# A change to a kernel

A Trainium2 kernel in raw Bass. Each change is traced through the code before it is run; then its result is given, and at the end why.

## The inputs

From the reference program:

~~~python
D_MODEL = 2048
BATCH = 1
SEQ = 256
DEPTH = 1
DEC_BATCH = 8
DEC_SEQ = 16
PAST_LEN = 128
CHUNK = 64
Q_BLOCK = 128
SPARSE_Q_BLOCK = CHUNK
MLA_HEADS = D_MODEL // 256
MLA_NOPE = 128
MLA_ROPE = 64
MLA_V = 128
KV_LORA = 512
DSA_HEADS = D_MODEL // 256
DSA_HEAD_DIM = 128
IDX_HEADS = 16
IDX_DIM = 64
TOPK_MAX = 256
N_BUCKETS = 32
MAX_DISTANCE = 128
ROPE_THETA = 10000.0
EPS = 1e-6
WIDTH_A = MLA_HEADS * MLA_V
WIDTH_B = DSA_HEADS * DSA_HEAD_DIM
MIX_WIDTH = WIDTH_A + WIDTH_B
IN_SPLITS = (MLA_HEADS * (MLA_NOPE + MLA_ROPE), KV_LORA, MLA_ROPE, WIDTH_A,
             WIDTH_B, WIDTH_B, WIDTH_B, IDX_HEADS * IDX_DIM, IDX_DIM, IDX_HEADS, WIDTH_B)
IN_WIDTH = sum(IN_SPLITS)
kernel_name = "hybrid_mla_dsa_streaming_step"
_drawn_inputs = setup_inputs
def setup_inputs(seed: int = 0) -> dict:
    key = jax.random.key(seed)
    ks = jax.random.split(key, 24)
    nrm = lambda k, shape, s=1.0: jax.random.normal(k, shape, jnp.float32) * s
    return {
        "x_prompt": nrm(ks[0], (BATCH, SEQ, D_MODEL)),
        "x_sample": nrm(ks[1], (DEC_BATCH, DEC_SEQ, D_MODEL)),
        "cache_mla_ckv": nrm(ks[2], (DEPTH, DEC_BATCH, PAST_LEN, KV_LORA)),
        "cache_mla_krope": nrm(ks[3], (DEPTH, DEC_BATCH, PAST_LEN, MLA_ROPE)),
        "cache_dsa_k": nrm(ks[4], (DEPTH, DEC_BATCH, PAST_LEN, DSA_HEADS, DSA_HEAD_DIM)),
        "cache_dsa_v": nrm(ks[5], (DEPTH, DEC_BATCH, PAST_LEN, DSA_HEADS, DSA_HEAD_DIM)),
        "cache_idx_k": nrm(ks[6], (DEPTH, DEC_BATCH, PAST_LEN, IDX_DIM)),
        "c_prompt": nrm(ks[7], (BATCH, D_MODEL)),
        "c_sample": nrm(ks[8], (DEC_BATCH, D_MODEL)),
        "w_ada": nrm(ks[9], (DEPTH, D_MODEL, 3 * D_MODEL), 0.5 * D_MODEL ** -0.5),
        "b_ada": nrm(ks[10], (DEPTH, 3 * D_MODEL), 0.02),
        "ln_gain": 1.0 + nrm(ks[11], (DEPTH, D_MODEL), 0.02),
        "w_in": nrm(ks[12], (DEPTH, D_MODEL, IN_WIDTH), D_MODEL ** -0.5),
        "mla_kv_gain": 1.0 + nrm(ks[13], (DEPTH, KV_LORA), 0.02),
        "w_uk": nrm(ks[14], (DEPTH, MLA_HEADS, MLA_NOPE, KV_LORA), KV_LORA ** -0.5),
        "w_uv": nrm(ks[15], (DEPTH, MLA_HEADS, MLA_V, KV_LORA), KV_LORA ** -0.5),
        "rel_bias": nrm(ks[16], (N_BUCKETS, DSA_HEADS), 0.5),
        "out_gain_a": 1.0 + nrm(ks[17], (DEPTH, WIDTH_A), 0.02),
        "out_gain_b": 1.0 + nrm(ks[18], (DEPTH, WIDTH_B), 0.02),
        "w_out": nrm(ks[19], (DEPTH, MIX_WIDTH, D_MODEL), MIX_WIDTH ** -0.5),
        "final_gain": 1.0 + nrm(ks[20], (D_MODEL,), 0.02),
    }
def setup_inputs(seed=0):
    import zlib
    import numpy as np
    out = dict(_drawn_inputs(seed))
    spreads = {}
    factors = {'mla_kv_gain': 7.98,
     'out_gain_a': 156.158,
     'out_gain_b': 162.162,
     'final_gain': 23.331,
     'cache_mla_ckv': 8.0,
     'cache_mla_krope': 8.0}
    for name, (base, spread) in spreads.items():
        noise = np.random.default_rng([zlib.crc32(name.encode()), seed]).standard_normal(out[name].shape)
        drawn = base * np.exp(spread * noise) if base else spread * noise
        out[name] = __import__('jax').numpy.asarray(drawn.astype(out[name].dtype))
    for name, factor in factors.items():
        out[name] = (out[name] * factor).astype(out[name].dtype)
    return out
~~~

## The kernel

This version passes the check below. Parts that the changes do not touch are left out, as marked.

~~~python
from contextlib import ExitStack
import numpy as np
import concourse.bass as bass
from concourse import mybir
F32 = mybir.dt.float32
F32R = mybir.dt.float32r
ALU = mybir.AluOpType
ACT = mybir.ActivationFunctionType
AX = mybir.AxisListType
P = 128
D = 2048
KT = D // P
NT = 3
TOK = NT * P
SEQ, DB, DS, PAST = 256, 8, 16, 128
HEADS, HD, ROPE, LORA = 8, 128, 64, 512
CB = LORA // P
IH, IE = 16, 64
NKEY = PAST + DS
# ... lines 20 to 38 left out
def chunks():
# ... lines 40 to 44 left out
    for kind in ("qi", "qb", "gb"):
# ... lines 46 to 49 left out
CHUNKS = chunks()
CHUNK_OF = {ch[:2]: c for c, ch in enumerate(CHUNKS)}
def units():
# ... lines 53 to 67 left out
    for n, u in enumerate(dense):
        out.append(u)
        if CHUNKS[u[0]][0] in ("qi", "qb") and u[1] % 2:
# ... lines 71 to 74 left out
UNITS = units()
FIRST_UNIT = {ch[:2]: UNITS.index((c, 0)) for c, ch in enumerate(CHUNKS)}
def rings():
    slots, before, counts, last = [], [], [0, 0], {}
    for u, (c, _) in enumerate(UNITS):
# ... lines 80 to 92 left out
        at = order.index(u)
# ... lines 94 to 98 left out
SPLIT_UNITS = [u for u, (c, _) in enumerate(UNITS) if CHUNKS[c][0] not in WHOLE]
SPLIT_OF = {u: n for n, u in enumerate(SPLIT_UNITS)}
W3_UNITS = [UNITS.index((CHUNK_OF["wo", 3], k)) for k in range(KT // 2)]
GB3_UNITS = [UNITS.index((CHUNK_OF["gb", 3], k)) for k in range(KT // 4)]
LAST_UNIT = {ch[:2]: UNITS.index((c, KT // ch[2] - 1)) for c, ch in enumerate(CHUNKS)}
# ... lines 104 to 107 left out
def banks():
    out, before, ring = [], [], 0
    for kind, j, _, nb in CHUNKS:
# ... lines 111 to 124 left out
            if kind != "kb" or j:
                ring += nb
        before.append([sum(x.count(b) for x in out) for b in mine])
        out.append(mine)
    return out, before
BANKS, BEFORE = banks()
STEP_BANKS = {
# ... lines 132 to 138 stand in the diff
ROUNDS += [(0, 3 * n, 3) for n in range(2)] + [(0, 6, 2)]
def plan():
    rows = [[] for _ in UNITS]
    def put(u, *steps):
        rows[u] += steps
    def run(u, kind, n, stride=1):
        for i in range(n):
# ... lines 146 to 152 left out
    for q in range(4):
        u = LAST_UNIT["ada", q]
# ... lines 155 to 157 left out
    u = LAST_UNIT["ada", 3]
# ... lines 159 to 164 left out
    u = LAST_UNIT["ckv", 0] + 1
    put(u, ("ckn", 0))
    run(u + 1, "ckT", NT)
    u = LAST_UNIT["m1", 0] + 1
    put(u, ("rk", 0))
    run(u + 1, "kiT", NT)
# ... lines 171 to 174 left out
    for h in range(HEADS + 1):
        if h < HEADS:
            put(max(u + h - 4, LAST_UNIT["m1", 0] + 5), ("ld_uk", h))
# ... lines 178 to 181 left out
    u = max(u + HEADS + 5, LAST_UNIT["qn", 3] + 1)
# ... lines 183 to 208 left out
    assert u < LAST_UNIT["qi", 0]
    run(u, "osq", 8)
    put(u + 8, ("ysq", 0))
    run(u + 6, "kic", 2)
    u = max(u + 9, LAST_UNIT["ga", 3] + 2)
    for i in range(8):
        put(max(u + i - 3, u - 1), ("ld_g", i))
# ... lines 216 to 228 stand in the diff
    put(u + 2 * len(ROUNDS) + 2, ("comb", 0))
    put(u - 7, ("ld_k", 0), ("ld_k", 1))
    put(u + 1, ("kl", 0))
    put(u + 2, ("kl", 1), ("ld_k", 2))
    put(u + 4, ("kl", 2))
    u = max(u + 2 * len(ROUNDS) + 3, LAST_UNIT["gate", 1])
# ... lines 235 to 251 left out
    for h in range(HEADS + 2):
        for kind, lag in (("dp", 0), ("dt", 1), ("dv", 2)):
# ... lines 254 to 260 left out
    for i in range(8):
        v = max(u + 2 + i // 2, LAST_UNIT["gb", i // 2] + (6 if i >= 6 else 2))
# ... lines 263 to 273 left out
def uses():
    count, table = {"S": 0, "T": 0, "O": 0}, {}
    for row in PLAN:
        for kind, i in row:
            for bank in STEP_BANKS.get(kind, ""):
                if kind == "iacc" and i:
                    table[kind, i, bank] = table[kind, i - 1, bank]
                    continue
                table[kind, i, bank] = count[bank]
# ... lines 283 to 292 stand in the diff
    for i in range(1, 8):
        large = np.where(n * n >= 64 * 2 ** i, 8 + i, large)
    return np.where(rel > 0, 16, 0) + np.where(n < 8, n, large)
def constants():
    eye = np.eye(P, dtype=np.float32)
    pos = np.concatenate([np.arange(SEQ), PAST + np.arange(P) % DS]).astype(np.float32)
    freqs = np.power(np.float32(10000.0), -np.arange(32, dtype=np.float32) / np.float32(32))
# ... lines 300 to 314 left out
def program(nc, i, o, ctx):
# ... lines 316 to 331 left out
    comb = fixed("comb", [P, DB, NKEY])
# ... lines 333 to 339 left out
    hankel_s = fixed("hankel_s", [P, NKEY])
    wis = fixed("wis", [P, NT, IH])
# ... lines 342 to 345 left out
    def at(name, kib, shape, dt=F32):
        off = u0 + int(kib * 1024)
        assert off + 4 * int(np.prod(shape[1:])) <= 229344, name
        return nc.alloc_sbuf_tensor_at(name, shape, dt, offset=off)
# ... lines 350 to 368 left out
    kid = at("kid", 77.5, [P, NT, 2, IE])
# ... lines 370 to 376 left out
    kiT = at("kiT", 44.5, [P, TOK])
# ... lines 378 to 386 left out
    krcT = at("krcT", 28, [P, DB, NKEY])
# ... lines 388 to 390 left out
    ckvcT = at("ckvcT", 62, [P, 2, CB, NKEY])
    wsel = at("wsel", 0, [P, DB, 2, P])
    kic = at("kic", 8, [P, DB, 2, IE])
    kicT = at("kicT", 28, [P, DB, NKEY])
    q_iT = at("q_iT", 16, [P, HEADS, SEQ])
    q_isT = at("q_isT", 24, [P, DB, HEADS, DS])
    idx = at("idx", 33, [P, NT, SEQ])
# ... lines 398 to 404 stand in the diff
    rstd_y = at("rstd_y", 65, [P, TOK])
    gl = at("gl", 66.5, [P, GL, TOK])
    gl_b = at("gl_b", 62, [P, 8, TOK])
    def gate_slot(n):
        return (gl[:, n % GL, :], f"gl_in{n % GL}", 16 * (n // GL + 1)) if n < 8 else (gl_b[:, n - 8, :], f"gl_b_in{n - 8}", 16)
    osqs = [osq, at("osq_b", 42, [P, 2, TOK])]
# ... lines 411 to 419 left out
    kcT = at("kcT", 28, [P, HEADS, NKEY])
# ... lines 421 to 434 left out
    bank = {n: nc.alloc_psum_tensor(f"bank{n}", [P, 512], F32) for n in "STO"}
# ... lines 436 to 438 left out
    nsel_d = nc.dram_tensor("mask_scratch", [P, NKEY], F32).ap()
# ... lines 440 to 443 left out
    def sem(name):
        if name not in sems:
            sems[name] = ctx.enter_context(nc.semaphore(name))
        return sems[name]
# ... lines 448 to 450 left out
    full = {b: sem(f"bank_{b}_full") for b in "STO"}
    free = {b: sem(f"bank_{b}_free") for b in "STO"}
# ... lines 453 to 460 left out
    def unit_view(t, slot, kind, per):
        n = unit_cols(kind)
        return t[:, slot, 0:per * n].rearrange("p (k n) -> p k n", n=n)
# ... lines 464 to 467 left out
    def unit_sources(kind, j, k0, k1):
        ks = slice(k0, k1)
# ... lines 470 to 481 left out
        c0, w = {"ckv": (CKV0, 512), "kb": (KB0, 512), "vb": (VB0, 512), "ga": (GA0, 256), "qi": (QI0, 256),
                 "gb": (GB0, 256), "qb": (QB0, 256)}[kind]
        return [(0, w, w_in[:, ks, c0 + j * w:c0 + (j + 1) * w])]
    parts = [{"m0": 3, "m1": 3, "qn": 2, "ada": 2}.get(CHUNKS[c][0], 1) for c, _ in UNITS]
# ... lines 486 to 500 left out
    def filled(eng, kind, n, b=None):
        b = b or STEP_BANKS[kind][-1]
        eng.wait_ge(full[b], USES[kind, n, b] + 1)
    def emptied(eng, kind, n, b=None):
        b = b or STEP_BANKS[kind][-1]
        eng.wait_ge(free[b], USES[kind, n, b] + 1)
    def moved(eng, kind, j):
        c = CHUNK_OF[kind, j]
        for b, before in zip(BANKS[c], BEFORE[c]):
            eng.wait_ge(proj_free[b], before + 1)
# ... lines 511 to 518 left out
    def _(sp):
# ... lines 520 to 524 left out
        for u in LOADS:
            c, k = UNITS[u]
            kind, j, per, _ = CHUNKS[c]
# ... lines 528 to 546 left out
    def _(pool):
# ... lines 548 to 722 left out
    def _(act):
        chain = sem("act_chain")
        links = [0]
        def link(ins):
            links[0] += 1
            ins.then_inc(chain, 1)
            act.wait_ge(chain, links[0])
        def copy(out, in_, scale=1.0, func=ACT.Copy, **kw):
            return nc.scalar.activation(out, in_, func, scale=scale, **kw)
        def split(u):
            c, k = UNITS[u]
            kind, j, per = CHUNKS[c][:3]
# ... lines 735 to 744 left out
        def evict(c, u):
            kind, j, per, nb = CHUNKS[c][:4]
# ... lines 747 to 817 left out
        def kiT_(t):
# ... lines 819 to 824 left out
            copy(kiT[:, P * t:P * (t + 1)], bank["S"][:, P:2 * P]).then_inc(free["S"], 1)
# ... lines 826 to 829 left out
        def qrsT_(n):
            for g, b in enumerate("TO"):
# ... lines 832 to 840 left out
        def expo(e, parts, src=None):
            for p0, w, s0 in parts:
                ins = nc.scalar.activation(probs[:, e, p0:p0 + w], probs[:, e, p0:p0 + w] if src is None else src,
# ... lines 844 to 851 left out
        def dp(h_):
            prompt_exp(h_, "dp")
# ... lines 854 to 867 left out
        def sample_exp(kind, b):
            act.wait_ge(sem(kind + "_max"), b + 1)
            e = b % 2
            expo(e, [(0, NKEY, 0)], bank["S"][:, 0:NKEY]).then_inc(free["S"], 1)
        def ss(b):
            sample_exp("ss", b)
        def ds(b):
            act.wait_ge(sem("ds_max"), b + 1)
            expo(b % 2, [(0, NKEY, 0)]).then_inc(sem("ds_exp"), 1)
# ... lines 877 to 892 left out
        def osq_(n):
            src = o_aT if n < 8 else o_bT
            if n == 0:
                emptied(act, "oa", 1)
            if n >= 8:
                emptied(act, "dv", n - 8)
            if n == 8:
                emptied(act, "dsn", 1)
# ... lines 901 to 914 left out
                act.wait_ge(unit_used, GB3_UNITS[n // 4] + 1)
            act.wait_ge(sem("y_done"), n + 1)
            src = o_aT if n < 8 else o_bT
            copy(hT_hi[:, n, :], src[:, n % 8, :]).then_inc(sem("hT_hi_ready"), 1)
        def kic_(n):
            filled(act, "kic", n, "T")
# ... lines 921 to 936 stand in the diff
                 bank["T"][:].rearrange("p (h s) -> p h s", s=P)).then_inc(free["T"], 1)
        def ks(b):
            filled(act, "ks", b, "T")
            if b:
                filled(act, "ds", b - 1)
            copy(kcT[:, 0:4, 0:P], bank["T"][:].rearrange("p (h s) -> p h s", s=P)).then_inc(free["T"], 1)
        steps = {"gains": gains, "bias": bias, "xsq": xsq, "xr": xr, "h": h, "ckn": ckn, "ckT": ckT,
                 "kiT": kiT_,
                 "qrT": qrT_, "qrsT": qrsT_, "vm": vm_, "mp": mp, "mt": mt, "krc": krc_, "st": st, "ss": ss, "sp": sp,
                 "osq": osq_, "ysq": ysq, "y": y, "yh": yh, "kic": kic_, "ip": ip, "is": is_, "kl": kl, "dp": dp,
# ... lines 947 to 957 left out
        copy(cs[:, :, 0], bank["S"][:, P:P + KT], func=ACT.Silu).then_inc(sem("cs_ready"), 1)
# ... lines 959 to 961 left out
        for u, (c, k) in enumerate(UNITS):
# ... lines 963 to 987 left out
    def _(dve):
        chain = sem("dve_chain")
        links = [0]
        def link(ins):
            links[0] += 1
            ins.then_inc(chain, 1)
            dve.wait_ge(chain, links[0])
        V = nc.vector
        def split(u):
            c, k = UNITS[u]
            kind, j, per = CHUNKS[c][:3]
# ... lines 999 to 1002 left out
            w = per * unit_cols(kind)
            V.tensor_tensor(w_lo[:, SLOT[u], 0:w], raw_of(u)[:, 0:w], high(u)[:, 0:w].bitcast(F32),
                            ALU.subtract).then_inc(lo_ready, 1)
        def xsq(t):
            dve.wait_ge(sem(f"x_in{t}"), 16)
            half = x_sb[:, t, D // 2:D]
            link(V.tensor_tensor_reduce(sqx[:, 1, :], half, half, 1.0, 0.0, ALU.mult, ALU.add,
                                        stat[:, 2 * t + 1:2 * t + 2]))
        def xr(_):
            dve.wait_ge(sem("xsq"), NT)
            sums = stat[:, 0:6].rearrange("p (t g) -> p t g", g=2)
            link(V.tensor_reduce(stat[:, 8:11], sums, AX.X, ALU.add))
            V.tensor_scalar(stat[:, 8:11], stat[:, 8:11], 1.0 / D, EPS, ALU.mult, ALU.add).then_inc(sem("xms"), 1)
            dve.wait_ge(sem("xrms"), 1)
            link(V.reciprocal(stat[:, 12:15], stat[:, 12:15]))
            for t in range(NT):
                V.tensor_scalar(xdiag[:, t, :], eye[:], stat[:, 12 + t:13 + t], None,
                                ALU.mult).then_inc(sem("xs_ready"), 1)
        def rb(n):
            filled(dve, "rb", n)
            V.tensor_copy(rbc[:], bank["S"][:, 0:TOK]).then_inc(free["S"], 1)
        def turned(kind, n, b, i):
            t, g = i % NT, i // NT
            emptied(dve, "rb", 0)
            filled(dve, kind, n)
            V.tensor_tensor(xsT[:, 4 * g:4 * g + 4, P * t:P * (t + 1)], bank[b][:].rearrange("p (k q) -> p k q", q=P),
                            rbc[:, P * t:P * (t + 1)].unsqueeze(1).broadcast_to([P, 4, P]),
                            ALU.mult).then_inc(free[b], 1)
# ... lines 1031 to 1038 left out
        def modT_(n):
# ... lines 1040 to 1044 left out
                ins = V.tensor_tensor(part[:, a], bank["O"][:, P * a:P * (a + 1)].rearrange("p (k j) -> p k j", j=32)[:, :, 0:9],
                                      b_cols[:, a].unsqueeze(2).broadcast_to([P, MQ, 9]), ALU.add)
            ins.then_inc(free["O"], 1)
            emptied(dve, "modT", n)
            V.scalar_tensor_tensor(out=part[:, 1], in0=part[:, 1], scalar=1.0, in1=gcol[:, MQ * n:MQ * (n + 1)]
                                   .unsqueeze(2).broadcast_to([P, MQ, 9]), op0=ALU.add,
                                   op1=ALU.mult).then_inc(sem("mod_ready"), 1)
# ... lines 1052 to 1067 left out
        def ckn(_):
            dve.wait_ge(sem("csq"), NT)
            V.tensor_scalar(stat[:, 20:23], stat[:, 16:19], 1.0 / LORA, EPS, ALU.mult, ALU.add).then_inc(sem("cms"), 1)
# ... lines 1071 to 1073 left out
            for t in range(NT):
                V.scalar_tensor_tensor(out=ckvn[:, t, :], in0=ckvn[:, t, :], scalar=stat[:, 24 + t:25 + t],
                                       in1=kvg[:], op0=ALU.mult, op1=ALU.mult).then_inc(sem("ckvn_ready"), 1)
# ... lines 1077 to 1089 left out
        def rk(_):
# ... lines 1091 to 1101 left out
            V.tensor_scalar(wis[:], misc[:, :, 128:144], IDX_SCALE, None, ALU.mult).then_inc(sem("rk_ready"), 1)
# ... lines 1103 to 1108 left out
            V.tensor_copy(wukT[:, h_ % 2], bank["T"][:].rearrange("p (k n) -> p k n", n=HD)).then_inc(free["T"], 1)
        def kn(h_):
            filled(dve, "kn", h_, "O")
            V.tensor_copy(knT[:, h_, :], bank["O"][:, 0:SEQ]).then_inc(free["O"], 1)
        def prompt_max(kind, h_, mask, between=None):
# ... lines 1114 to 1116 left out
                ins = V.tensor_tensor_reduce(probs[:, e, p0:p0 + w], bank["S"][:, p0:p0 + w], mask(p0, w), 1.0,
                                             -BIG, ALU.add, ALU.max, stat[:, 40 + 2 * e + s0:41 + 2 * e + s0])
            ins.then_inc(free["S"], 1)
            dve.wait_ge(free["S"], USES[kind, h_, "S"] + 1)
            V.tensor_scalar(stat[:, 32 + 2 * e:34 + 2 * e], stat[:, 40 + 2 * e:42 + 2 * e], -1.0, None,
                            ALU.mult).then_inc(sem(kind + "_max"), 1)
# ... lines 1123 to 1132 left out
        def masked_bias(h_):
            if h_ < HEADS:
                link(V.tensor_tensor(corner[:, h_ % 2, :], hankel[:, h_, P:SEQ], nsel[:, 0, 0:P], ALU.add))
                link(V.tensor_tensor(hankel[:, h_, :], hankel[:, h_, :], nsel[:, 1, :], ALU.add))
        def dp(h_):
# ... lines 1138 to 1141 left out
            prompt_max("dp", h_, lambda p0, w: corner[:, h_ % 2, :] if p0 == 0 else hankel[:, h_, :], masked_bias)
        def comb_(_):
            dve.wait_ge(sem("comb_in"), 16 * HEADS)
            dve.wait_ge(sem("hankel_s_in"), 16 * HEADS)
            link(V.tensor_tensor(comb[:], comb[:], hankel_s[:].unsqueeze(1).broadcast_to([P, DB, NKEY]), ALU.add))
        def mv(h_):
            filled(dve, "mv", h_, "O")
            V.tensor_copy(o_aT[:, h_, 0:SEQ], bank["O"][:, 0:SEQ]).then_inc(free["O"], 1)
        def dv(h_):
            filled(dve, "dv", h_, "O")
            V.tensor_copy(o_bT[:, h_, 0:SEQ], bank["O"][:, 0:SEQ]).then_inc(free["O"], 1)
# ... lines 1153 to 1156 left out
        def krc_(n):
            if n == 0:
                V.memset(krcT[ROPE:P].rearrange("p b s -> p (b s)"), 0.0)
                V.memset(probsT[:, :, P:2 * P], 0.0)
                V.tensor_copy(krcT[0:ROPE, :, P:NKEY],
                              krT[0][0:ROPE, SEQ:TOK].rearrange("p (b t) -> p b t", t=DS)).then_inc(sem("krc_new"), 1)
        def st(b):
# ... lines 1164 to 1167 left out
            V.tensor_copy(ckvcT[:, b % 2, :, P:NKEY],
                          ckvT[:, :, SEQ + DS * b:SEQ + DS * (b + 1)]).then_inc(sem("st_new"), 1)
        def sample_max(kind, b):
            filled(dve, kind, b, "S")
            e = b % 2
            if kind == "ss":
                V.tensor_reduce(stat[:, 32 + 2 * e:33 + 2 * e], bank["S"][:, 0:NKEY], AX.X, ALU.max,
                                negate=True).then_inc(sem("ss_max"), 1)
                dve.wait_ge(free["S"], USES["ss", b, "S"] + 1)
            else:
                V.tensor_tensor_reduce(probs[:, e, 0:NKEY], bank["S"][:, 0:NKEY], comb[:, b, :], 1.0, -BIG, ALU.add,
                                       ALU.max, stat[:, 40 + 2 * e:41 + 2 * e]).then_inc(free["S"], 1)
                dve.wait_ge(free["S"], USES["ds", b, "S"] + 1)
                V.tensor_scalar(stat[:, 32 + 2 * e:33 + 2 * e], stat[:, 40 + 2 * e:41 + 2 * e], -1.0, None,
                                ALU.mult).then_inc(sem("ds_max"), 1)
                dve.wait_ge(sem("ds_exp"), b + 1)
            link(V.reciprocal(stat[:, 44 + 2 * e:45 + 2 * e], stat[:, 36 + 2 * e:37 + 2 * e]))
            scale = stat[:, 44 + 2 * e:45 + 2 * e]
            if kind == "ss":
                V.tensor_scalar(probs[:, e, 0:NKEY], probs[:, e, 0:NKEY], scale, None,
                                ALU.mult).then_inc(sem("ss_probs"), 1)
            else:
                V.tensor_scalar(probs[:, e, 0:P], probs[:, e, 0:P], scale, None, ALU.mult)
                V.tensor_scalar(znew[:, b, DS * b:DS * (b + 1)], probs[:, e, P:NKEY], scale, None,
                                ALU.mult).then_inc(sem("ds_probs"), 1)
# ... lines 1193 to 1198 left out
            V.tensor_copy(qlT[:, :, b, :], bank["O"][:].rearrange("p (k q) -> p k q", k=CB)).then_inc(free["O"], 1)
# ... lines 1200 to 1203 left out
        def osq_(n):
            dve.wait_ge(sem("osq_ready"), n + 1)
            if n % 8:
                sq, total = osqs[n // 8], ysums[n // 8]
                V.tensor_tensor(total[:], sq[:, 0, :] if n % 8 == 1 else total[:], sq[:, n % 2, :], ALU.add).then_inc(sem("sq_summed"), 1)
                dve.wait_ge(sem("sq_summed"), 7 * (n // 8) + n % 8)
        def ysq(g):
            emptied(dve, "ysq", g)
            link(V.reciprocal(rstds[g][:], rstds[g][:]))
        def y(n):
            src = o_aT if n < 8 else o_bT
            blk = src[:, n % 8, :]
            link(V.scalar_tensor_tensor(out=blk, in0=blk, scalar=gcol[:, KT + n:KT + n + 1], in1=rstds[n // 8][:],
                                        op0=ALU.mult, op1=ALU.mult))
            dve.wait_ge(sem("gl_silu"), n + 1)
            V.tensor_tensor(blk, blk, gate_slot(n)[0], ALU.mult).then_inc(sem("y_done"), 1)
        def wsel_(_):
            dve.wait_ge(sem("wsel_zero"), 1)
            dve.wait_ge(sem("wcol_in"), 16 * HEADS)
            for b in range(DB):
                for a in range(2):
                    ins = V.tensor_scalar(wsel[:, b, a, DS * b:DS * (b + 1)], diag[:], wcol[:, b, a:a + 1], None,
                                          ALU.mult)
            ins.then_inc(sem("wsel_ready"), 1)
        def kic_(n):
            if n == 0:
                V.tensor_copy(kicT[:, :, P:NKEY],
                              kiT[:, SEQ:TOK].rearrange("p (b t) -> p b t", t=DS)).then_inc(sem("kic_new"), 1)
        def ip(n):
# ... lines 1233 to 1246 stand in the diff
            if b == DB - 1:
                filled(dve, "iacc", b, "O")
                link(V.memset(idx[:, 2, NKEY:NKEY + PAD_S], BIG))
                V.tensor_copy(idx[:, 2, 0:NKEY], bank["O"][:, 0:NKEY]).then_inc(free["O"], 1)
                emptied(dve, "iacc", b)
        def tk(n):
            t, r0, nr = ROUNDS[n]
            w = {0: P, 1: SEQ, 2: NKEY + PAD_S}[t]
            total = (TOPK_P if t < 2 else TOPK_S + PAD_S) // 8
            for r in range(r0, r0 + nr):
                src, dst = (idx, work) if r % 2 == 0 else (work, idx)
                link(V.max(mx8[:], src[:, t, 0:w]))
                link(V.match_replace(dst[:, t, 0:w], mx8[:], src[:, t, 0:w], TAKEN))
            if r0 + nr == total:
                V.tensor_scalar(nsel[:, t, 0:w], dst[:, t, 0:w], -2.0e38, NEG, ALU.is_ge,
                                ALU.mult).then_inc(sem("nsel_ready"), 1)
        def kl(t):
            filled(dve, "kl", t, "O")
            V.tensor_copy(kT[:, 4:8, P * t:P * (t + 1)],
                          bank["O"][:].rearrange("p (h s) -> p h s", s=P)).then_inc(free["O"], 1)
# ... lines 1267 to 1273 stand in the diff
            else:
                filled(dve, "ds", b - 1)
            for hh in range(HEADS):
                V.tensor_copy(qbd[:, hh, DS * (hh % 2):DS * (hh % 2 + 1)], q_bT[:, hh, SEQ + DS * b:SEQ + DS * (b + 1)])
            V.tensor_copy(kcT[:, :, P:NKEY], kT[:, :, SEQ + DS * b:SEQ + DS * (b + 1)]).then_inc(sem("ks_new"), 1)
            filled(dve, "ks", b, "O")
            V.tensor_copy(kcT[:, 4:8, 0:P], bank["O"][:].rearrange("p (h s) -> p h s", s=P)).then_inc(free["O"], 1)
# ... lines 1281 to 1287 left out
        def dsn(n):
            emptied(dve, "dsoT", DB - 1)
            filled(dve, "dsn", n)
            out = o_bT[:, 4 * n:4 * n + 4, SEQ:TOK]
            V.tensor_tensor(out, out, bank["O"][:].rearrange("p (h q) -> p h q", q=P), ALU.add).then_inc(free["O"], 1)
        steps = {"h": h, "hl": hl, "dsn": dsn, "xsq": xsq, "xr": xr, "rb": rb, "xT": xT, "xS": xS, "uvT": uvT, "modT": modT_, "ckn": ckn, "rk": rk, "rq": rq,
                 "ukT": ukT,
                 "kn": kn, "mp": mp, "dp": dp, "mv": mv, "dv": dv, "ql": ql, "krc": krc_, "st": st, "ss": ss, "ds": ds,
                 "so": so, "oa": oa, "osq": osq_, "ysq": ysq, "y": y, "wsel": wsel_, "kic": kic_, "ip": ip,
                 "iacc": iacc,
                 "tk": tk, "comb": comb_, "kl": kl, "ks": ks, "dsoT": dsoT}
        link(V.memset(stat[:], 0.0))
        V.memset(stat[:, 62:63], EPS).then_inc(sem("stat_set"), 1)
        V.memset(cs[:], 0.0).then_inc(sem("cs_zero"), 1)
        def last_norm(t):
# ... lines 1303 to 1306 left out
            V.scalar_tensor_tensor(out=res[:, t, 1536:D], in0=res[:, t, 1536:D], scalar=rstd, in1=fgain[:, 1536:D],
                                   op0=ALU.mult, op1=ALU.mult)
            V.tensor_scalar(res[:, t, D // 2:1536], res[:, t, D // 2:1536], rstd, None,
                            ALU.mult).then_inc(sem("y_hi"), 1)
        for u in range(LEAD):
            split(u)
        for u, (c, k) in enumerate(UNITS):
# ... lines 1314 to 1316 left out
            if last_unit(u) and kind == "gate":
                dve.wait_ge(unit_used, u + 1)
                dve.wait_ge(sem("gate_b_in"), 64)
                V.tensor_tensor(modA[:, j, :], ps[4][:, 0:256], modA[:, j, :], ALU.add).then_inc(proj_free[4], 1)
# ... lines 1321 to 1325 left out
            if kind == "wo":
                cols = slice(512 * j, 512 * (j + 1))
# ... lines 1328 to 1331 left out
                for t, b in enumerate(BANKS[c]):
# ... lines 1333 to 1336 left out
                    V.tensor_tensor(gtmp[:, t, :], ps[b][:], gateB[:, t // 2, cols],
                                    ALU.mult).then_inc(proj_free[b], 1)
                    dve.wait_ge(proj_free[b], BEFORE[c][t] + 1)
                    V.tensor_tensor(res[:, t, cols], res[:, t, cols], gtmp[:, t, :],
                                    ALU.add).then_inc(sem("res_ready"), 1)
# ... lines 1342 to 1345 left out
                for t in range(NT):
                    dve.wait_ge(sem("fsq"), NT * j + t + 1)
                    ins = V.tensor_tensor(res[:, t, cols], res[:, t, cols], fgain[:, cols], ALU.mult)
                link(ins)
                if j == 2:
                    link(V.tensor_reduce(stat[:, 52:55], ssq_y[:, :, 0:3], AX.X, ALU.add))
                    V.tensor_scalar(stat[:, 52:55], stat[:, 52:55], 1.0 / D, EPS, ALU.mult,
                                    ALU.add).then_inc(sem("fms"), 1)
    @block.tensor
    def _(pe):
        mm, tr = nc.tensor.matmul, nc.tensor.transpose
        def take(kind, n, b):
            if USES[kind, n, b]:
                pe.wait_ge(free[b], USES[kind, n, b])
            return bank[b]
        def products(u):
            c, k = UNITS[u]
            kind, j, per, nb = CHUNKS[c]
            if kind not in WHOLE:
                pe.wait_ge(lo_ready, SPLIT_OF[u] + 1)
                hi_ = high(u)[:, 0:per * unit_cols(kind)].rearrange("p (k n) -> p k n", k=per)
                lo_ = unit_view(w_lo, SLOT[u], kind, per)
# ... lines 1368 to 1380 left out
            if (kind, j) in (("kb", 0), ("ga", 0), ("ga", 1)) or kind == "wo":
                pe.wait_ge(sem("hT_ready"), per * (k + 1) + (KT if kind == "wo" else 0))
# ... lines 1383 to 1436 left out
        def gains(n):
            pe.wait_ge(sem("small_in"), 96)
            tr(take("gains", n, "S")[:, 0:64], gains_in[0:64, :], eye[0:64, 0:64]).then_inc(full["S"], 1)
        def bias(n):
            mm(take("bias", n, "O")[0:HEADS, :], relb[0:32, :], onehot[0:32, :], start=True,
               stop=True).then_inc(full["O"], 1)
        def rb(n):
            pe.wait_ge(sem("xs_ready"), NT)
            mm(take("rb", n, "S")[:, 0:TOK], ones[:], xdiag[:].rearrange("p t q -> p (t q)"), start=True,
               stop=True).then_inc(full["S"], 1)
        def turn(kind, n, b, i):
# ... lines 1448 to 1452 left out
            ins.then_inc(full[b], 1)
# ... lines 1454 to 1457 left out
        def uvT(h_):
# ... lines 1459 to 1464 left out
            ins.then_inc(full["S"], 1)
        def modT_(n):
# ... lines 1467 to 1470 left out
            ins.then_inc(full["O"], 1)
        def ckT(t):
# ... lines 1473 to 1478 left out
            ins.then_inc(full["T"], 1)
        def kiT_(t):
# ... lines 1481 to 1483 left out
            tr(out[:, P:2 * P], kid[:, t].rearrange("p a e -> p (a e)"), eye[:]).then_inc(full["S"], 1)
        def qrT_(t):
# ... lines 1486 to 1489 left out
            ins.then_inc(full["T"], 1)
        def qrsT_(n):
            pe.wait_ge(sem("rq_ready"), NT)
            for g, b in enumerate("TO"):
# ... lines 1494 to 1496 left out
                ins.then_inc(full[b], 1)
        def ukT(h_):
# ... lines 1499 to 1502 left out
            ins.then_inc(full["T"], 1)
        def kn(h_):
            pe.wait_ge(free["T"], USES["ukT", h_, "T"] + 1)
# ... lines 1506 to 1510 left out
            ins.then_inc(full["O"], 1)
        def vm_(n):
            out = take("vm", n, "O")
            t, g = n // 2, n % 2
            if n == 0:
                pe.wait_ge(free["S"], USES["uvT", 7, "S"] + 1)
            for q in range(CB):
                ins = mm(out[:], ckvT[:, q, P * t:P * (t + 1)], wuvT[:, q, 512 * g:512 * (g + 1)], start=q == 0,
                         stop=q == CB - 1)
            ins.then_inc(full["O"], 1)
        def prompt_T(kind, scores, h_):
            pe.wait_ge(sem(scores + "_probs"), h_ + 1)
            out = take(kind, h_, "T")
            for q in range(3):
                ins = tr(out[:, P * q:P * (q + 1)], probs[:, h_ % 2, P * q:P * (q + 1)], eye[:])
            ins.then_inc(full["T"], 1)
        def prompt_values(kind, probs_kind, h_, v):
            pe.wait_ge(free["T"], USES[probs_kind, h_, "T"] + 1)
            out = take(kind, h_, "O")
            cols = slice(HD * h_, HD * (h_ + 1))
            mm(out[:, 0:SEQ], v[:, 0, cols], probsT[:, h_ % 2, 0:SEQ], start=True, stop=False)
            mm(out[:, P:SEQ], v[:, 1, cols], probsT[:, h_ % 2, SEQ:3 * P], start=False,
               stop=True).then_inc(full["O"], 1)
        def mp(h_):
            if h_ == 0:
                for j in range(4):
                    moved(pe, "qn", j)
                pe.wait_ge(free["O"], USES["vm", 3, "O"] + 1)
            out = take("mp", h_, "S")
            for t, c0, w in ((0, 0, P), (1, P, 2 * P)):
                rows = slice(P * t, P * (t + 1))
                mm(out[:, c0:c0 + w], qnT[:, h_, rows], knT[:, h_, 0:w], start=True, stop=False)
                ins = mm(out[:, c0:c0 + w], qrT[:, h_ // 2, rows], krT[h_ % 2][:, 0:w], start=False, stop=True)
            ins.then_inc(full["S"], 1)
# ... lines 1545 to 1548 left out
        def ql(h_):
            n = HEADS + h_
            pe.wait_ge(sem(f"wuk_in{n % 2}"), 16 * (n // 2 + 1))
            out = take("ql", h_, "O")
            for q in range(CB):
                ins = mm(out[:, P * q:P * (q + 1)], wuk[:, n % 2, P * q:P * (q + 1)], qnT[:, h_, SEQ:TOK], start=True,
                         stop=True)
            ins.then_inc(full["O"], 1)
        def krc_(n):
            pe.wait_ge(sem("krc_in"), 16)
            out = take("krc", n, "T")
            for q in range(4):
                ins = tr(out[0:ROPE, P * q:P * (q + 1)], krc[:, 4 * n + q, :], eye[:])
            ins.then_inc(full["T"], 1)
        def st(b):
            pe.wait_ge(sem(f"ckvc_in{b % 4}"), 16 * (b // 4 + 1))
            out = take("st", b, "T")
            for q in range(CB):
                ins = tr(out[:, P * q:P * (q + 1)], ckvc[:, b % 4, P * q:P * (q + 1)], eye[:])
            ins.then_inc(full["T"], 1)
        def ss(b):
            pe.wait_ge(free["T"], USES["st", b, "T"] + 1)
            pe.wait_ge(sem("st_new"), b + 1)
            pe.wait_ge(sem("krc_new"), 1)
            if b == 0:
                pe.wait_ge(free["O"], USES["ql", 7, "O"] + 1)
            out = take("ss", b, "S")
            for q in range(CB):
                mm(out[:, 0:NKEY], qlT[:, q, b, :], ckvcT[:, b % 2, q, :], start=q == 0, stop=False)
            mm(out[:, 0:NKEY], qrsT[:, b].rearrange("p h t -> p (h t)"), krcT[:, b, :], start=False,
               stop=True).then_inc(full["S"], 1)
        def sp(b):
            pe.wait_ge(sem("ss_probs"), b + 1)
            out = take("sp", b, "S")
            tr(out[:, P:2 * P], probs[:, b % 2, 0:P], eye[:])
            tr(out[0:DS, 2 * P:3 * P], probs[:, b % 2, P:NKEY], eye[:]).then_inc(full["S"], 1)
        def so(b):
            pe.wait_ge(free["S"], USES["sp", b, "S"] + 1)
            pe.wait_ge(sem(f"cnew_in{b % 2}"), 16 * (b // 2 + 1))
            out = take("so", b, "O")
            for q in range(CB):
                cols = slice(P * q, P * (q + 1))
                mm(out[:, cols], ckvc[:, b % 4, cols], probsT[:, b % 2, 0:P], start=True, stop=False)
                ins = mm(out[:, cols], cnew[:, b % 2, cols], probsT[:, b % 2, P:2 * P], start=False, stop=True)
            ins.then_inc(full["O"], 1)
        def oa(n):
            out = take("oa", n, "O")
            for q4 in range(4):
                h_ = 4 * n + q4
                for q in range(CB):
                    ins = mm(out[:, P * q4:P * (q4 + 1)], wuvT[:, q, HD * h_:HD * (h_ + 1)],
                             qlT[:, q, :, DS * h_:DS * (h_ + 1)], start=q == 0, stop=q == CB - 1)
            ins.then_inc(full["O"], 1)
        def ysq(g):
            pe.wait_ge(sem("sq_summed"), 7 * (g + 1))
            mm(take("ysq", g, "O")[:, 0:TOK], ones[:], ysums[g][:], start=True, stop=True).then_inc(full["O"], 1)
        def kic_(n):
            pe.wait_ge(sem("kic_in"), 32)
            out = take("kic", n, "T")
            for q in range(4):
# ... lines 1609 to 1642 stand in the diff
            ins.then_inc(full["O"] if b == DB - 1 else sem("iacc_pe"), 1)
        def keys_T(kind, n, slot):
            pe.wait_ge(sem(f"kload_in{slot % 2}"), 16 * (slot // 2 + 1))
            for g, b in enumerate("TO"):
                out = take(kind, n, b)
                for q in range(4):
                    h_ = 4 * g + q
                    ins = tr(out[:, P * q:P * (q + 1)], kload[:, slot % 2, HD * h_:HD * (h_ + 1)], eye[:])
                ins.then_inc(full[b], 1)
        def kl(t):
            keys_T("kl", t, t)
        def ks(b):
            keys_T("ks", b, NT + b)
        def dp(h_):
            if h_ == 0:
                for j in range(4):
                    moved(pe, "qb", j)
                pe.wait_ge(free["T"], USES["kl", 2, "T"] + 1)
                pe.wait_ge(free["O"], USES["kl", 2, "O"] + 1)
            out = take("dp", h_, "S")
            for t, c0, w in ((0, 0, P), (1, P, 2 * P)):
                ins = mm(out[:, c0:c0 + w], q_bT[:, h_, P * t:P * (t + 1)], kT[:, h_, 0:w], start=True, stop=True)
            ins.then_inc(full["S"], 1)
        def dt(h_):
            prompt_T("dt", "dp", h_)
        def dv(h_):
            if h_ == 0:
                pe.wait_ge(sem("vp_in"), 16)
            prompt_values("dv", "dt", h_, vp)
        def ds(b):
            if b == 0:
                for j in range(4):
                    moved(pe, "qb", j)
            pe.wait_ge(sem("ks_new"), b + 1)
            out = take("ds", b, "S")
            pe.wait_ge(free["T"], USES["ks", b, "T"] + 1)
            pe.wait_ge(free["O"], USES["ks", b, "O"] + 1)
            quads = [slice(32 * g, 32 * (g + 1)) for g in range(4)]
            for m in range(2):
                for g, r in enumerate(quads):
                    ins = mm(out[r, 0:NKEY], qbd[:, 2 * g + m, :], kcT[:, 2 * g + m, :], start=m == 0, stop=m == 1)
            ins.then_inc(full["S"], 1)
        def dsp(b):
            pe.wait_ge(sem("ds_probs"), b + 1)
            out = take("dsp", b, "S")
            tr(out[:, P:2 * P], probs[:, b % 2, 0:P], eye[:])
            tr(out[:, 2 * P:3 * P], znew[:, b, :], eye[:]).then_inc(full["S"], 1)
        def dso(b):
            emptied(pe, "dsp", b)
            pe.wait_ge(sem("vc_in"), 16 * (b + 1))
            out = take("dso", b, "O")
            for m in range(2):
                for g in range(4):
                    r, cols = slice(32 * g, 32 * (g + 1)), slice(HD * (2 * g + m), HD * (2 * g + m + 1))
                    ins = mm(out[r, P * m:P * (m + 1)], probsT[:, b % 2, r], vc[:, cols], start=True, stop=True)
            ins.then_inc(full["O"], 1)
        def dsoT(b):
            emptied(pe, "dso", b)
            out = take("dsoT", b, "T")
            for m in range(2):
                ins = tr(out[:, P * m:P * (m + 1)], dsoS[:, P * m:P * (m + 1)], eye[:])
            ins.then_inc(full["T"], 1)
        def dsn(n):
            pe.wait_ge(sem("vs_in"), 16)
            emptied(pe, "dsp", DB - 1)
            out = take("dsn", n, "O")
            for q in range(4):
                h_ = 4 * n + q
                ins = mm(out[:, P * q:P * (q + 1)], vs[:, HD * h_:HD * (h_ + 1)], pnew[n][:, q, :], start=True,
                         stop=True)
            ins.then_inc(full["O"], 1)
        steps = {"gains": gains, "bias": bias, "rb": rb, "xT": xT, "xS": xS, "uvT": uvT, "modT": modT_, "ckT": ckT, "kiT": kiT_, "qrT": qrT_,
                 "qrsT": qrsT_, "ukT": ukT, "kn": kn, "vm": vm_, "mp": mp, "mt": mt, "mv": mv, "ql": ql, "krc": krc_,
                 "st": st, "ss": ss, "sp": sp, "so": so, "oa": oa, "ysq": ysq, "kic": kic_, "ip": ip, "is": is_,
                 "iacc": iacc, "kl": kl, "ks": ks, "dp": dp, "dt": dt, "dv": dv, "ds": ds, "dsp": dsp, "dso": dso, "dsoT": dsoT,
# ... lines 1718 to 1721 left out
        tr(bank["S"][:, P:P + KT], c_rows[0:KT, 1, :], eye[0:KT, 0:KT]).then_inc(sem("cT_pe"), 1)
# ... lines 1723 to 1732 left out
_OUTS = [("y_p", (1, SEQ, D)), ("y_s", (DB, DS, D)),
         ("ckv_p", (1, 1, SEQ, LORA)), ("krope_p", (1, 1, SEQ, ROPE)), ("k_p", (1, 1, SEQ, HEADS, HD)),
         ("v_p", (1, 1, SEQ, HEADS, HD)), ("idxk_p", (1, 1, SEQ, IE)),
         ("ckv_s", (1, DB, DS, LORA)), ("krope_s", (1, DB, DS, ROPE)), ("k_s", (1, DB, DS, HEADS, HD)),
         ("v_s", (1, DB, DS, HEADS, HD)), ("idxk_s", (1, DB, DS, IE))]
def kernel(**inputs):
# ... lines 1739 to 1742 left out
    arrays, ins, outs = {}, {}, {}
    for name in _INS:
        arrays[f"in_{name}"] = _np.ascontiguousarray(inputs[name])
        ins[name] = None
    for name, a in constants().items():
        arrays[f"in_{name}"] = _np.ascontiguousarray(a)
        ins[name] = None
    for name in ins:
        a = arrays[f"in_{name}"]
        ins[name] = nc.dram_tensor(f"in_{name}", a.shape, mybir.dt.from_np(a.dtype), kind="ExternalInput").ap()
    for name, shape in _OUTS:
        outs[name] = nc.dram_tensor(f"out_{name}", shape, F32, kind="ExternalOutput").ap()
# ... lines 1755 to 1757 left out
~~~

## The check

Each version is built for the chip and then run in the instruction-level simulator with its race detector on. The run must end, and the outputs must be finite and agree with the reference within bounds. A version can fail by a data race, a semaphore race, a deadlock, NaN or inf, wrong values, a read of memory that it has not written, or a refusal by the build. The simulator fills memory that was never written with NaN and refuses most reads of bytes that still belong to an earlier tile. The race detector takes semaphore waits and drains, with what follows from them, as order. Queue order serves between TensorE's matmuls and transposes, except in the row-tile case below; on another engine it does not order a compute instruction's write after an earlier compute instruction's read, whatever the distance. It also counts as data races, when nothing orders them, two engines on one PSUM bank and 32-partition quadrant, reads included; two matmuls from different row tiles of one tiling mode into one bank and quadrant; and two Pool instructions in which different Q7 cores both read or both write the same 16 partitions, the cores being counted from each operand's start partition. A wait on an engine's compute instruction covers its earlier compute instructions. Most reads of SBUF or PSUM bytes last written under another tensor's name are refused, padding included.

## Change 1, to the kernel above

~~~diff
--- before.py
+++ after.py
@@ -132,7 +132,7 @@
     "gains": "S", "bias": "O", "xT": "T", "xS": "S", "rb": "S", "uvT": "S", "modT": "O", "ckT": "T", "kiT": "S", "qrT": "T", "qrsT": "TO",
     "ukT": "T", "kn": "O", "vm": "O", "mp": "S", "mt": "T", "mv": "O", "ql": "O", "krc": "T",
     "st": "T", "ss": "S", "sp": "S", "so": "O", "oa": "O", "ysq": "O",
-    "kic": "T", "ip": "S", "is": "T", "iacc": "O", "kl": "TO", "dp": "S", "dt": "T", "dv": "O",
+    "kic": "T", "ip": "ST", "is": "ST", "iacc": "O", "kl": "TO", "dp": "S", "dt": "T", "dv": "O",
     "ks": "TO", "ds": "S", "dsp": "S", "dso": "O", "dsoT": "T", "dsn": "O",
 }
 ROUNDS = [(2, 0, 3), (2, 3, 2)] + [(1, 3 * n, 3) for n in range(2)] + [(1, 6, 2)]
@@ -216,13 +216,14 @@
         put(u + i, ("y", i))
     assert u + 8 < FIRST_UNIT["qb", 0]
     u = LAST_UNIT["qi", 3] + 1
+    for n, v in enumerate((LAST_UNIT["qi", 0] + 2, LAST_UNIT["qi", 1] + 2, LAST_UNIT["qi", 1] + 4,
+                           LAST_UNIT["qi", 2] + 2, u + 8, u + 9)):
+        put(v, ("ip", n))
     for i in range(9):
         if i:
             put(u + i, ("iacc", i - 1))
         if i < 8:
-            put(u + i, ("ip", i), ("is", i))
-    for i in range(8, 12):
-        put(u + i, ("ip", i))
+            put(u + i, ("is", i))
     u += 8
     run(u, "tk", len(ROUNDS), 2)
     put(u + 2 * len(ROUNDS) - 1, ("ld_mask", 0))
@@ -283,10 +284,7 @@
                 count[bank] += 1
     return table
 USES = uses()
-def index_heads(n):
-    per = 2 if n < 8 else 4
-    m = n % 8
-    return [2 * per * (m // 2) + m % 2 + 2 * q for q in range(per)]
+INDEX_PARTS = [(1, 0, 2, 0), (1, 4, 2, 1), (0, 0, 4, 1), (1, 8, 2, 2), (1, 12, 2, 3), (0, 8, 4, 3)]
 def rel_bucket(rel):
     n = np.abs(rel)
     large = np.full(n.shape, 8)
@@ -398,7 +396,7 @@
     work = at("work", 36, [P, NT, SEQ])
     nsel = at("nsel", 39, [P, NT, SEQ])
     mx8 = at("mx8", 42, [P, 8])
-    rl = at("rl", 58, [P, 512])
+    rl = [at("rl0", 58, [P, 512]), at("rl1", 42.25, [P, 512])]
     rls = at("rls", 60, [P, 2, NKEY])
     osq = at("osq", 62, [P, 2, TOK])
     ysum = at("ysum", 65, [P, TOK])
@@ -921,16 +919,17 @@
             copy(kicT[:, 4 * n:4 * n + 4, 0:P],
                  bank["T"][:].rearrange("p (b s) -> p b s", s=P)).then_inc(free["T"], 1)
         def ip(n):
-            filled(act, "ip", n, "S")
             if n:
                 act.wait_ge(sem("ip_sum"), n)
-            nc.scalar.activation(rl[:], bank["S"][:], ACT.Relu).then_inc(free["S"], 1)
+            for a, b in enumerate("ST"):
+                filled(act, "ip", n, b)
+                nc.scalar.activation(rl[a][:], bank[b][:], ACT.Relu).then_inc(free[b], 1)
         def is_(b):
-            filled(act, "is", b, "T")
             if b:
                 act.wait_ge(sem("iacc_pe"), b)
-            nc.scalar.activation(rls[:].rearrange("p a s -> p (a s)"), bank["T"][:, 0:2 * NKEY],
-                                 ACT.Relu).then_inc(free["T"], 1)
+            for a, name in enumerate("ST"):
+                filled(act, "is", b, name)
+                nc.scalar.activation(rls[:, a, :], bank[name][:, 0:NKEY], ACT.Relu).then_inc(free[name], 1)
         def kl(t):
             filled(act, "kl", t, "T")
             copy(kT[:, 0:4, P * t:P * (t + 1)],
@@ -1233,14 +1232,17 @@
             if n == 0:
                 V.tensor_copy(idx[:, 0, 0:P], negmask[:, 0:P])
                 link(V.tensor_copy(idx[:, 1, :], negmask[:, P:3 * P]))
-            dve.wait_ge(free["S"], USES["ip", n, "S"] + 1)
-            t, per, w = (1, 2, SEQ) if n < 8 else (0, 4, P)
-            for q, g in enumerate(index_heads(n)):
-                ins = V.scalar_tensor_tensor(out=idx[:, t, 0:w], in0=rl[:, w * q:w * (q + 1)],
-                                             scalar=wis[:, t, g:g + 1], in1=idx[:, t, 0:w],
-                                             op0=ALU.mult, op1=ALU.add)
-                if q < per - 1:
-                    link(ins)
+            t, g0, per, _ = INDEX_PARTS[n]
+            w = SEQ if t else P
+            for a, b in enumerate("ST"):
+                emptied(dve, "ip", n, b)
+                for q in range(per):
+                    g = g0 + a + 2 * q
+                    ins = V.scalar_tensor_tensor(out=idx[:, t, 0:w], in0=rl[a][:, w * q:w * (q + 1)],
+                                                 scalar=wis[:, t, g:g + 1], in1=idx[:, t, 0:w],
+                                                 op0=ALU.mult, op1=ALU.add)
+                    if a == 0 or q < per - 1:
+                        link(ins)
             ins.then_inc(sem("ip_sum"), 1)
             dve.wait_ge(sem("ip_sum"), n + 1)
         def iacc(b):
@@ -1267,7 +1269,7 @@
         def ks(b):
             if b == 0:
                 emptied(dve, "iacc", DB - 1)
-                dve.wait_ge(sem("ip_sum"), 12)
+                dve.wait_ge(sem("ip_sum"), len(INDEX_PARTS))
                 moved(dve, "qb", 3)
                 V.memset(znew[:], 0.0)
                 link(V.memset(qbd[:], 0.0))
@@ -1609,34 +1611,33 @@
                 ins = tr(out[:, P * q:P * (q + 1)], kic[:, 4 * n + q].rearrange("p a e -> p (a e)"), eye[:])
             ins.then_inc(full["T"], 1)
         def ip(n):
-            out = take("ip", n, "S")
-            if n == 0:
-                for j in range(4):
-                    moved(pe, "qi", j)
-            t, per, w = (1, 2, SEQ) if n < 8 else (0, 4, P)
-            for q, g in enumerate(index_heads(n)):
-                r = slice(IE * (g % 2), IE * (g % 2 + 1))
-                ins = mm(out[:, w * q:w * (q + 1)], q_iT[r, g // 2, P * t:P * (t + 1)], kiT[r, 0:w], start=True,
-                         stop=True)
-            ins.then_inc(full["S"], 1)
+            t, g0, per, chunk = INDEX_PARTS[n]
+            moved(pe, "qi", chunk)
+            outs = [take("ip", n, b) for b in "ST"]
+            w = SEQ if t else P
+            for q in range(per):
+                for a, b in enumerate("ST"):
+                    r = slice(IE * a, IE * (a + 1))
+                    ins = mm(outs[a][:, w * q:w * (q + 1)], q_iT[r, g0 // 2 + q, P * t:P * (t + 1)], kiT[r, 0:w],
+                             start=True, stop=True)
+                    if q == per - 1:
+                        ins.then_inc(full[b], 1)
         def is_(b):
-            out = take("is", b, "T")
+            moved(pe, "qi", 3)
+            outs = [take("is", b, name) for name in "ST"]
             if b == 0:
                 pe.wait_ge(sem("kic_new"), 1)
                 pe.wait_ge(free["T"], USES["kic", 1, "T"] + 1)
-            for a in range(2):
+            for a, name in enumerate("ST"):
                 r = slice(IE * a, IE * (a + 1))
-                if a:
-                    ins.then_inc(sem("is_even"), 1)
-                    pe.wait_ge(sem("is_even"), b + 1)
-                ins = mm(out[:, NKEY * a:NKEY * (a + 1)], q_isT[r, b].rearrange("p h t -> p (h t)"), kicT[r, b, :],
-                         start=True, stop=True)
-            ins.then_inc(full["T"], 1)
+                mm(outs[a][:, 0:NKEY], q_isT[r, b].rearrange("p h t -> p (h t)"), kicT[r, b, :],
+                   start=True, stop=True).then_inc(full[name], 1)
         def iacc(b):
             if b == 0:
                 take("iacc", b, "O")
                 pe.wait_ge(sem("wsel_ready"), 1)
-            pe.wait_ge(free["T"], USES["is", b, "T"] + 1)
+            for name in "ST":
+                pe.wait_ge(free[name], USES["is", b, name] + 1)
             for a in range(2):
                 ins = mm(bank["O"][:, 0:NKEY], wsel[:, b, a, :], rls[:, a, :], start=b == a == 0,
                          stop=b == DB - 1 and a == 1)
~~~

### Trace

1. Hunks in diff order.
- `STEP_BANKS`: "ip" and "is" go from one PSUM bank to both, S and T.
- `plan`: twelve ip steps become six. Four go to rows after `LAST_UNIT["qi", 0..2]`, and two to u+8 and u+9. The is and iacc rows stay.
- `INDEX_PARTS` replaces `index_heads`: (tile, first head, heads per bank, qi chunk).
- `rl` becomes a list, rl0 at 58 KiB and rl1 at 42.25 KiB.
- ACT `ip`, `is_`: one Relu per bank, each incrementing its own `free`.
- DVE `ip`: two bank loops over `rl[a]`. DVE `ks`: waits `ip_sum` for 6.
- PE `ip`, `is_`, `iacc`: even heads go to S, odd heads to T; `moved` is per chunk; "is_even" is gone; iacc waits both banks.

2. Head coverage. For t=1 the parts are (g0=0, per=2), 4, 8 and 12. With `g = g0 + a + 2 * q`, part 0 gives S heads 0, 2 and T heads 1, 3; part 4 gives 12, 14 and 13, 15. All 16 occur once. For t=0, (0,4) gives 0..7 and (8,4) gives 8..15. PE indexes `q_iT[r, g0 // 2 + q]`: part 3 (g0=8) uses pairs 4, 5, which are heads 8, 9, 10, 11. DVE pairs `rl[0]` column block q with wis head 8+2q, and `rl[1]` with 9+2q. They match. Width is 2*256 or 4*128, so 512 columns: one full 2 KiB bank, and all of rl.

3. Are the chunks ready? A qi chunk is 256 columns, so two head pairs. Part 0 needs pairs 0, 1 (chunk 0); part 1 pairs 2, 3 (chunk 1); part 2 pairs 0..3 (chunk 1, with chunk 0 already awaited by part 0); part 3 chunk 2; part 4 chunk 3; part 5 pairs 4..7 (chunks 2 and 3, both awaited). `is_` reads all of `q_isT[r, b]`. It waits for chunk 3, and PE has passed the waits for 0, 1 and 2 in rows before u = `LAST_UNIT["qi", 3] + 1`. The evict body is left out; the removed loop relied on the same `moved` wait for each chunk. Rows two after a chunk's last unit are no tighter than the old row, which came one after chunk 3.

4. Row tiles. K is 64, so a=0 runs at rows 0–63 and a=1 at rows 64–127. Does any bank get both without a wait? `outs[0]` is S and takes only a=0; `outs[1]` is T and takes only a=1, in `ip` and `is_` alike. The Trainium skill, on PSUM bank collisions, says different row tiles may not reach one bank at once, and here they never do. The wait on "is_even" kept the two apart inside T; separate banks make it needless. The next user of either bank passes `take`, which waits for `free[b]`, and that follows the ACT read which followed `full[b]`.

5. Accumulation bits. Within S, the q=1 matmul has start=True and clears bits for the bank, not data. The Trainium skill on PSUM says the bytes outside the output keep their values. Every block is a single-matmul group, so nothing is overwritten. In `is_` each bank holds one group of 144 columns.

6. Counts. `uses` adds one to S and one to T for each ip and each is. PE increments `full[b]` once per bank, at `q == per - 1` in ip and on the only matmul in is. ACT increments `free[b]` once each. Does a bank's full cover the q=0 matmul? It is earlier on the same row tile, so yes. Can two increments of one full race? A second comes only after `take` has waited for the consumer of the first. All engines walk the same plan rows, so kic (T), ip, is and kl (TO) meet in one order; in row old u+9, ip 5 stands ahead of kl 0.

7. rl reuse. ACT part n waits `ip_sum` ≥ n before writing either half. DVE increments `ip_sum` on its last instruction of the part, after both `emptied(dve, "ip", n, b)` waits. First trip: no wait, as rl has no earlier reader. Middle, n=3: waits 3, covering DVE part 2's reads of rl0 and rl1. Last, n=5: waits 5. `ks` waits 6, the reachable total; a left 12 would have hung, and the printed one is changed.

8. DVE chain. For a=0 every instruction is linked; for a=1 all but the last, which increments `ip_sum` and is then awaited. Each update of idx therefore has a wait before the next reads it. At n=0 the second copy is linked and covers the first copy of idx[:,0].

9. rls and iacc. `is_(b)` waits `iacc_pe` ≥ b before writing rls, and iacc(b-1) stands before is(b) in row u+b. iacc(b) waits both frees, so both Relu halves have landed. For b=0 the kic waits remain. b=7 ends with `full["O"]`; no is follows it.

10. Deadlock question for the tail: row old u+8 holds ip 4, iacc 7, tk 0. PE ip 4 takes S and T after is 7, which ACT frees after iacc 6. ACT ip 4 waits `ip_sum` 4 from part 3, long past. tk on t=1 starts four rows later, and on t=0 ten rows later, after ip 5. Every wait points to an earlier plan position.

11. Space. rl1 covers 42.25–44.25 KiB. mx8 ends at 42.03, nsel at 42, and kiT, which ip reads, starts at 44.5. No overlap there. osq_b covers 42–45, but osq 8 first waits `emptied(act, "dv", 0)`, a DVE step planned after all ip steps, so rl1's reads are past. Both Relus write all 512 words before DVE reads them under the same names.

12. Earlier tenants, now that ip starts sooner. osq begins at a row below `LAST_UNIT["qi", 0]`, so before ip 0. ACT's osq 0 waits `emptied(act, "oa", 1)`, which follows the last MLA products on PE and the earlier DVE steps. DVE has waited `osq_ready` 1 before its copies into idx (33–36 KiB). That orders the MLA-phase reads by PE, ACT and DVE. Printed buffers live in that window (kicT 28–32.5, q_iT 16–24, osq 62–65, ysum from 65) avoid 33–36, 42.25–44.25 and 58–60. Some allocations and the Pool and SP bodies are left out, so a DMA tenant of those bytes stays unseen.

13. Operands. idx, rl and wis all start at partition 0, so no quadrant mismatch arises. Matmul operands share partitions `r`; PSUM outputs are fp32, one bank each. ACT reads of S run while PE may write T, which is another bank.

14. Weighing: the printed lines show no fault. The riskiest new access is ACT's earlier write of rl1 at 42.25 KiB, closed by osq 0's wait on oa for the old tenants and by the dv wait before osq_b. What remains is a left-out tenant or a left-out wait tied to the old count of twelve. A pass is the forecast.

Verdict before the run: it passes the check (chance of passing: 80 in 100).

### Result

The version passed the check. It also gave the right result on a Trainium2 chip.

## Why change 1 passed

A near version deadlocked:

~~~text
DeadlockException: Deadlock detected!
simulate(): machine quiescent with 7 timeline(s) still parked — deadlock:
  Core 0: DVE is stuck at I-3342 (EventSemaphore, just before kernel.py:1274): ip_sum (Sem218) is 6 and must be >= 12. Everything found on this core that adds to it has run; DVE I-3223 (TensorScalarPtr, kernel.py:1241) is the last in program order.
  Core 0: SP is stuck at I-713 (DMACopy, kernel.py:537): unit_used (Sem118) is 217 and must be >= 218. PE I-8188 (Matmult, kernel.py:1419) would add 1, but comes 42 instructions after I-8143, where PE is stuck; 46 more instructions would add to it.
[cut]
~~~

From that version to this one:

~~~diff
--- before.py
+++ after.py
@@ -1270,5 +1270,5 @@
             if b == 0:
                 emptied(dve, "iacc", DB - 1)
-                dve.wait_ge(sem("ip_sum"), 12)
+                dve.wait_ge(sem("ip_sum"), len(INDEX_PARTS))
                 moved(dve, "qb", 3)
                 V.memset(znew[:], 0.0)
~~~

The change cuts the prompt index work from twelve `ip` steps to six, so DVE's `ins.then_inc(sem("ip_sum"), 1)` now runs six times. The place most easily missed stands in another step: `ks` at b = 0 waited for the literal 12 before it clears `znew` and `qbd`. The version here has `dve.wait_ge(sem("ip_sum"), len(INDEX_PARTS))`; `INDEX_PARTS` has six entries, and `plan` puts six `("ip", n)`, so the wait asks for exactly what is reached.

The near version differs in that line alone. Its message names it: "ip_sum (Sem218) is 6 and must be >= 12", with everything that adds to it already run. DVE parks for ever; SP's stall on `unit_used` at 217 follows, since PE, which would add the 218th, is stuck as well. The rule, that a semaphore wait must not exceed the increments issued, comes from the code and the message.

The other sharp place is the removed "is_even" wait. It kept the matmuls of rows 0–63 and 64–127 apart inside T. Now each row tile has its own bank through `outs[a]`, which meets the PSUM page's rule against different row tiles in one bank at once.

The trace in hindsight. The forecast was right. Step 7 decided it: "`ks` waits 6, the reachable total; a left 12 would have hung", just what the near run shows. Step 4 closed the row-tile risk correctly.

Step 10 is right in "tk on t=1 starts four rows later, and on t=0 ten rows later". `ROUNDS` has two entries for t=2, then three for t=1, at stride 2: t=1 starts four rows after old u+8, as said, and t=0 starts at entry 5, ten rows after, so the numbers hold. The printed code shows no step of the trace to be false.

Steps 3 and 12 rested partly on left-out lines, the evict body and the Pool and SP bodies. The passes settle those doubts for the simulator's check and, by a right result, for that chip run.

To carry over. When a change alters how many times a step runs, find every wait on the semaphore that step increments, in other steps too, and compare its threshold with the new total.
